# A change to a kernel

A Trainium2 kernel in raw Bass. Each change is traced through the code before it is run; then its result is given, and at the end why.

## The inputs

From the reference program:

~~~python
D_MODEL = 1024
BATCH = 1
SEQ = 512
DEPTH = 2
DEC_BATCH = 1
DEC_SEQ = 32
PAST_LEN = 1024
CHUNK = 64
Q_BLOCK = 128
N_MEM = 256
EPS = 1e-6
NEG_BIG = -1e30
EXP_CLIP = 80.0
FOX_HEADS = 8
FOX_DIM = 64
FOX_BIAS_INIT = 2.0
MLA_HEADS = 4
MLA_Q_RANK = 384
MLA_KV_RANK = 256
MLA_NOPE = 128
MLA_ROPE = 64
MLA_V = 128
ROPE_THETA = 10000.0
HG_HEADS = 4
HG_DK = 128
HG_DV = 128
X_HEADS = 4
X_DIM = 128
D_FF = 4 * D_MODEL
N_BRANCH = 3
BRANCH_W = 512
IN_SIZES = (FOX_HEADS * FOX_DIM, FOX_HEADS * FOX_DIM, FOX_HEADS * FOX_DIM, FOX_HEADS,
            MLA_Q_RANK, MLA_KV_RANK, MLA_ROPE,
            HG_HEADS * HG_DK, HG_HEADS * HG_DK, HG_HEADS * HG_DV, HG_HEADS * HG_DV,
            D_MODEL, D_MODEL, D_MODEL)
D_IN = sum(IN_SIZES)
kernel_name = 'hybrid_streaming_encoder_step'
~~~

The reference program's inputs, by name, type and shape:

~~~text
x_prompt: float32 [1, 512, 1024]
x_sample: float32 [1, 32, 1024]
cache_fox_k: float32 [2, 1, 1024, 8, 64]
cache_fox_v: float32 [2, 1, 1024, 8, 64]
cache_fox_logf: float32 [2, 1, 1024, 8]
cache_mla_ckv: float32 [2, 1, 1024, 256]
cache_mla_kpe: float32 [2, 1, 1024, 64]
state_hgrn: float32 [2, 1, 4, 128, 128]
cache_mem_k: float32 [2, 1, 256, 4, 128]
cache_mem_v: float32 [2, 1, 256, 4, 128]
mem_prompt: float32 [1, 256, 1024]
w_in: float32 [2, 1024, 7368]
b_fox: float32 [2, 8]
g_mla_q: float32 [2, 384]
w_mla_uq: float32 [2, 384, 768]
g_mla_kv: float32 [2, 256]
w_mla_ukv: float32 [2, 256, 1024]
g_hgrn_out: float32 [2, 128]
lb_hgrn: float32 [2, 512]
w_branch: float32 [2, 3, 512, 1024]
w_out: float32 [2, 1024, 1024]
w_xq: float32 [2, 1024, 512]
w_mem_k: float32 [2, 1024, 512]
w_mem_v: float32 [2, 1024, 512]
w_xo: float32 [2, 512, 1024]
w_up: float32 [2, 1024, 4096]
w_down: float32 [2, 4096, 1024]
g_norm: float32 [2, 6, 1024]
~~~

## The kernel

This version passes the check below. Parts that the changes do not touch are left out, as marked.

~~~python
from contextlib import ExitStack
import numpy as np
import concourse.bass as bass
from concourse import mybir
F32 = mybir.dt.float32
F32R = mybir.dt.float32r
U8 = mybir.dt.uint8
ALU = mybir.AluOpType
ACT = mybir.ActivationFunctionType
AX = mybir.AxisListType
P = 128
D_MODEL, SEQ, DEPTH, DEC_SEQ, PAST_LEN = 1024, 512, 2, 32, 1024
CHUNK, N_MEM, EPS, NEG_BIG, EXP_CLIP = 64, 256, 1e-6, -1e30, 80.0
FOX_HEADS, FOX_DIM = 8, 64
MLA_HEADS, MLA_Q_RANK, MLA_KV_RANK, MLA_NOPE, MLA_ROPE, MLA_V = 4, 384, 256, 128, 64, 128
ROPE_THETA = 10000.0
HG_HEADS, HG_DIM = 4, 128
X_HEADS, X_DIM = 4, 128
D_FF = 4 * D_MODEL
NT = SEQ + DEC_SEQ
HALF = NT // 2
TB = SEQ // P
KT = D_MODEL // P
# ... lines 24 to 29 left out
MLP_GROUPS = D_FF // D_MODEL
# ... lines 31 to 37 left out
K_ID, K_ONES, K_CAUSAL, K_CHUNK, K_SAMPLE, K_ROT = 0, 128, 256, 384, 512, 544
K_COS, K_SIN, K_RESET, K_SEL = 672, 672 + NT, 672 + 2 * NT, 672 + 3 * NT
K_HEAD = K_SEL + 256
K_END = K_HEAD + FOX_HEADS
# ... lines 42 to 47 stand in the diff
class Turns:
    def __init__(self):
        self.fills, self.uses, self.of, self.layer = {}, {}, {}, None
    def add(self, bank, name, parts=1):
# ... lines 52 to 66 left out
def weight_slots():
# ... lines 68 to 86 left out
    w_in(C_HF, 4, "hf"), w_in(C_HG, 4, "hg"), w_in(C_HQ, 4, "hq"), w_in(C_HI, 4, "hi")
# ... lines 88 to 94 left out
    for g in range(MLP_GROUPS):
# ... lines 96 to 115 left out
def plan_layer(t, count, layer):
    t.layer = layer
    def gemm(*names):
        for n in names:
            if n in THIRDS:
                t.add(THIRDS[n][0], (n, 0)), t.add(THIRDS[n][1], (n, 1))
                continue
            t.add(f"G{count['g'] % 2}", n)
            count["g"] += 1
# ... lines 125 to 130 left out
        for tb in range(TB + 1):
# ... lines 132 to 160 left out
    def branch(b, memory=False):
        for j in range(KT // 2):
# ... lines 163 to 166 left out
            for i in MEMORY_AT.get((b, j), ()):
                gemm(memory_name(i))
    stat(0)
    gemm(*[("fq", n) for n in range(4)], *[("fk", n) for n in range(4)], ("ff", 0), *[("fv", n) for n in range(4)])
    tokens("fk")
    for tb in range(TB + 1):
# ... lines 173 to 176 left out
    for g in range(2):
# ... lines 178 to 180 left out
        if g == 0:
            gemm(*[("foxs", 1, "KT", j) for j in range(4)])
# ... lines 183 to 188 left out
    gemm(*[("cq", n) for n in range(QT)])
    gemm(("ckv", 0))
    stat(1)
    gemm(*[("ckv", n) for n in range(1, MT)], ("kpe", 0))
# ... lines 193 to 195 left out
    gemm(*[("qn", h) for h in range(4)], ("qpe", 0), ("qpe", 1))
# ... lines 197 to 201 left out
    for h in range(4):
        gemm(("kn", h))
    for tb in range(TB):
        gemm(("vm", tb))
# ... lines 206 to 209 left out
    branch(1)
    gemm(*[(k, n) for k in ("hf", "hg", "hq", "hi") for n in range(4)])
    gate("hi"), gate("hi 2")
# ... lines 213 to 220 stand in the diff
                tr(("hg", "O", h - 1)), tr(("hg", "Os", h - 1))
            if h < HG_HEADS and lv in HG_GATE_AT:
                a = HG_GATE_AT.index(lv)
                t.add(("A0", "A1")[a], (("gate", 2, HG_GATE + h), a))
        if h < HG_HEADS:
            tr(("hg", "kdT", h)), tr(("hg", "kdTs", h))
        if h == HG_HEADS - 1:
            gate("kd")
    gate("hg")
    gemm(*[("hg", "feat", f) for f in range(4)])
    branch(2, memory=True)
    for n in range(KT):
        gemm(("out", n), *[memory_name(i) for i in MEMORY_AT.get(("out", n), ())])
# ... lines 234 to 238 left out
    gemm(*[("xq", n) for n in range(4)])
# ... lines 240 to 242 left out
    gemm(*[("xo", n) for n in range(KT)])
    stat(5)
    stat(6)
    for g in range(MLP_GROUPS):
        gemm(*[("up", g, n) for n in range(KT)])
        if g == MLP_GROUPS - 1 and layer + 1 < DEPTH:
            tr(("vec",))
        gemm(*[("down", g, n) for n in range(KT)])
# ... lines 251 to 264 left out
def hybrid_encoder(nc, A, O):
    with ExitStack() as ctx:
# ... lines 267 to 284 left out
        masks = sb("level_masks", [P, NL, P], U8)
# ... lines 286 to 292 left out
        acc_rs = sb("square_sum_and_rs", [P, 2, NT])
        acc, rs, PT = acc_rs[:, 0, :], acc_rs[:, 1, :], acc_rs
        eg = sb("gate_exp", [P, 2, NT])
# ... lines 296 to 303 left out
        R = alternatives(
# ... lines 305 to 314 left out
            [("hgap0", [P, 2176], F32), ("ho_tok", [P, TB, 512], F32), ("hsq", [P, HG_DIM], F32),
             ("hST", [P, TB, P], F32), ("hAT", [P, 2, TB, P], F32),
             ("hATs", [DEC_SEQ, 2, DEC_SEQ], F32), ("hkdT", [P, TB, P], F32), ("hkdTs", [DEC_SEQ, P], F32),
             ("hS0", [P, HG_HEADS, P], F32), ("hSf", [P, HG_HEADS, P], F32),
# ... lines 319 to 322 left out
        S = alternatives(
# ... lines 324 to 329 left out
            [("ckv", [P, MT, NT], F32), ("wukv", [P, MT, 1024], F32),
             ("qn", [P, 4, NT], F32), ("qpe", [P, 2, NT], F32), ("kn", [P, 4, SEQ], F32),
# ... lines 332 to 340 left out
            [("hq", [P, 4, NT], F32), ("hf", [P, 4, NT], F32), ("hk", [P, 4, NT], F32), ("hg", [P, 4, NT], F32),
             ("hv", [P, TB, 512], F32), ("hv_s", [DEC_SEQ, 512], F32), ("ho_s", [DEC_SEQ, 512], F32),
             ("hE", [P, 2, NT], F32)],
# ... lines 344 to 358 left out
        BANK = {"G0": psum[:, 0:2, :], "G1": psum[:, 2:4, :], "A0": psum[:, 4, :], "A1": psum[:, 5, :],
                "T": psum[:, 6, :], "O": psum[:, 7, :]}
        SCORES = psum[:, 4:7, :].rearrange("p a b -> p (a b)")
        ident, ones = cst[:, K_ID:K_ID + P], cst[:, K_ONES:K_ONES + P]
# ... lines 363 to 368 stand in the diff
        high_split, weights_split = sem("high_split"), sem("weights_split")
        vector_chain, scalar_chain = sem("vector_chain"), sem("scalar_chain")
        square_ready, square_sum_ready, rs_ready = sem("square_ready"), sem("square_sum_ready"), sem("rs_ready")
# ... lines 372 to 376 left out
        hl_diff, hl_exp, hl_scaled = sem("hl_diff"), sem("hl_exp"), sem("hl_scaled")
        hd_diff, hd_exp, hd_scaled = sem("hd_diff"), sem("hd_exp"), sem("hd_scaled")
        zeros_ready = sem("zeros_ready")
        sigmoid_ready = sem("sigmoid_ready")
        r_hi_ready, r_lo_ready = sem("r_hi_ready"), sem("r_lo_ready")
# ... lines 382 to 393 left out
        PER_LAYER = [
            (square_ready, sum(NORMS)), (square_sum_ready, len(NORMS) - len(PE_SUMS)), (rs_ready, len(NORMS)),
            (h32_ready, KT), (h_hi_ready, H_PARTS), (h_lo_ready, H_PARTS), (x_ready, 3 * KT),
            (cqn_ready, 1), (rope_ready, 3), (row_max, 68), (sample_probs, 4), (o_hi_ready, 19),
# ... lines 398 to 404 stand in the diff
            (DMA["out"], 32), (DMA["x_out"], 16), (DMA["x_back"], 16)]
        def since(s, n):
            return n + layer_now[0] * next(per for of, per in PER_LAYER if of is s)
# ... lines 408 to 410 left out
        def filled(eng, name, part=None, l=None):
            bank, fills, _, parts = turn(name, l)
            eng.wait_ge(FILLED[bank], fills + (parts if part is None else part))
# ... lines 414 to 416 left out
        def bank_free(pe, name):
            bank, _, uses, _ = turn(name)
            if uses:
                pe.wait_ge(EMPTIED[bank], uses)
            return BANK[bank]
        def bank_of(name):
            return BANK[turn(name)[0]]
        def one_bank(bank):
            return bank[:, 0, :] if len(bank.shape) == 3 else bank
        def fill_sem(name):
            return FILLED[turn(name)[0]]
# ... lines 428 to 431 left out
        def pieces(name):
            if name in THIRDS:
                return [((name, a), bank_of((name, a))[:, 0:HALF], slice(a * HALF, (a + 1) * HALF)) for a in range(2)]
# ... lines 435 to 441 left out
        def g_tile(name, rows=P):
            return bank_of(name)[0:rows, :, 0:HALF]
# ... lines 444 to 521 left out
                                    w_hi[:, at % SPLIT, :].bitcast(F32), ALU.subtract).then_inc(weights_split, 1)
        def level_view(tile, lv):
            w = 2 * LEVELS[lv]
            return tile[:, 0:SEQ if w > DEC_SEQ else NT].rearrange("p (b w) -> p b w", w=w)
# ... lines 526 to 532 stand in the diff
            emptied(pool, ("br", 1, KT - 1)), emptied(pool, ("br", 1, KT - 2))
            nc.gpsimd.memset(R["hAT"][:, :, :, :], 0.0).then_inc(zeros_ready, 1)
# ... lines 535 to 544 stand in the diff
        def pool_layer(pool, l):
            for s in range(N_SLOTS):
                if not SLOT_OF["gate", 2, HG_GATE] <= s < SLOT_OF["gate", 2, HG_GATE + HG_HEADS]:
                    split_slot(pool, l, s)
# ... lines 549 to 558 left out
        def gemm(pe, name, hi, lo, cols=(0, NT), wait_h=None, wait_r=None):
            G = bank_free(pe, name)
            whi, wlo = slot_weights(pe, name)
            kt = whi.shape[1]
            n = cols[1] - cols[0]
            parts = [(0, HALF), (HALF, NT)] if n == NT else [cols]
            order = [(k, a) for a in range(len(parts)) for k in range(kt)]
            if wait_h is not None or wait_r is not None:
                order = [(k, a) for k in range(kt) for a in range(len(parts))]
            for k, a in order:
                c0, c1 = parts[a]
                if a == 0 and wait_h is not None:
                    pe.wait_ge(h_lo_ready, since(h_lo_ready, wait_h + k + 1))
                if a == 0 and wait_r is not None:
                    pe.wait_ge(r_lo_ready, since(r_lo_ready, wait_r + k + 1))
                dst = G[:, a, 0:c1 - c0]
                pe.matmul(dst, whi[:, k, :], hi[:, k, c0:c1], start=k == 0, stop=False)
                pe.matmul(dst, whi[:, k, :], lo[:, k, c0:c1], start=False, stop=False)
                last = pe.matmul(dst, wlo[:, k, :], hi[:, k, c0:c1], start=False, stop=k == kt - 1)
            last.then_inc(fill_sem(name), 1)
        SQUARES = {0: S["sqx"], 4: sq, 6: sq}
        def square_tile(pe, k, t):
            pe.wait_ge(square_ready, since(square_ready, SQ0[k] + t + 1))
            for a in range(2):
                name = ("stat", k, a)
                dst = bank_free(pe, name) if t == 0 else bank_of(name)
                last = pe.matmul(dst[:, 0:HALF], ones, SQUARES[k][:, t, a * HALF:(a + 1) * HALF],
                                 start=t == 0, stop=t == KT - 1)
                if t == KT - 1:
                    last.then_inc(fill_sem(name), 1)
        def norm_products(pe, k, names, hi, lo, base):
            banks, split = [], []
            for name in names:
                banks.append(bank_free(pe, name))
                split.append(slot_weights(pe, name))
            for t in range(KT):
                pe.wait_ge(h_lo_ready, since(h_lo_ready, base + t + 1))
                for name, G, (whi, wlo) in zip(names, banks, split):
# ... lines 597 to 602 left out
                    if t == KT - 1:
                        last.then_inc(fill_sem(name), 1)
# ... lines 605 to 608 left out
        def half_product(pe, name, a, hi, lo):
# ... lines 610 to 616 left out
            last.then_inc(fill_sem((name, a)), 1)
# ... lines 618 to 623 left out
        def stat(pe, k):
            pe.wait_ge(square_sum_ready, since(square_sum_ready, k + 1 - sum(j < k for j in PE_SUMS)))
            for a in range(2):
                dst = bank_free(pe, ("stat", k, a))
                pe.matmul(dst[:, 0:HALF], ones, acc[:, a * HALF:(a + 1) * HALF], start=True, stop=True) \
                    .then_inc(fill_sem(("stat", k, a)), 1)
        def transposes(pe, name, pieces):
# ... lines 631 to 634 left out
            last.then_inc(fill_sem(name), 1)
# ... lines 636 to 638 left out
        def tokens(pe, kind, tiles):
            for tb in range(TB + 1):
# ... lines 641 to 647 left out
                last.then_inc(fill_sem((kind, "tok", tb)), 1)
        def attention(pe, kind, scores, values, dv, prepare):
            units = prompt_units(HEADS[kind])
            for i in range(len(units) + 3):
                if i < len(units):
                    qb, h = units[i]
                    dst = bank_free(pe, (kind, "S", i))[:, 0:keys(kind, qb)]
                    scores(pe, qb, h, dst).then_inc(fill_sem((kind, "S", i)), 1)
# ... lines 656 to 660 left out
                if i >= 3:
# ... lines 662 to 670 left out
                    last.then_inc(fill_sem(name), 1)
# ... lines 672 to 674 left out
        def sample_transposes(pe, kind, n_keys):
            Ps, _ = SBUF_P[kind]
            pe.wait_ge(sample_probs, since(sample_probs, SPROB[kind]))
            for j, b0 in enumerate(range(0, n_keys, 512)):
# ... lines 679 to 683 left out
                last.then_inc(fill_sem((kind, "PT", j)), 1)
# ... lines 685 to 701 left out
        def branch(pe, b):
            if b < 2:
                emptied(pe, (("fox", "mla")[b], "feat", 3))
            for n in range(0, KT, 2):
                gemm(pe, ("br", b, n), r_hi, r_lo, wait_r=0 if (b, n) == (2, 0) else None)
# ... lines 707 to 715 left out
        def pe_fox(pe):
# ... lines 717 to 722 left out
            gemm(pe, ("ff", 0), h_hi, h_lo, wait_h=H0)
# ... lines 724 to 728 left out
            for tb in range(TB + 1):
                c0, c1 = (P * tb, P * tb + P) if tb < TB else (SEQ, NT)
                name = ("flogf", tb)
                pe.matmul(bank_free(pe, name)[0:c1 - c0, 0:FOX_HEADS], S["flogT"][:, c0:c1],
                          ident[0:FOX_HEADS, 0:FOX_HEADS], start=True, stop=True).then_inc(fill_sem(name), 1)
# ... lines 734 to 736 left out
            for j in range(2):
# ... lines 738 to 742 left out
                last.then_inc(fill_sem(name), 1)
# ... lines 744 to 752 left out
            def cached_keys(name):
                _, g, _, j = name
                f, half = j // 2, j % 2
# ... lines 756 to 759 left out
            for g in range(2):
# ... lines 761 to 763 left out
                for bank, c0, c1 in chunks(("A0", "A1", "T")):
# ... lines 765 to 773 left out
                    last.then_inc(fill_sem((kind, "S", bank)), 1)
# ... lines 775 to 789 left out
                last.then_inc(fill_sem((kind, "PV")), 1)
# ... lines 791 to 793 left out
        def rot(pe, j, tile):
            for a in range(2):
                name = ("rot", j, a)
                pe.matmul(bank_free(pe, name)[:, 0:HALF], cst[:, K_ROT:K_ROT + P], tile[:, a * HALF:(a + 1) * HALF],
                          start=True, stop=True).then_inc(fill_sem(name), 1)
        def pe_mla(pe):
# ... lines 800 to 814 left out
            for n in range(6):
                name = ("qn", n) if n < 4 else ("qpe", n - 4)
                G = bank_free(pe, name)
# ... lines 818 to 823 left out
                last.then_inc(fill_sem(name), 1)
# ... lines 825 to 833 left out
            for h in range(4):
                G = bank_free(pe, ("kn", h))
# ... lines 836 to 838 left out
                last.then_inc(fill_sem(("kn", h)), 1)
            for tb in range(TB):
                G = bank_free(pe, ("vm", tb))
# ... lines 842 to 845 left out
                last.then_inc(fill_sem(("vm", tb)), 1)
# ... lines 847 to 853 left out
            def latent(name):
                kind = name[1]
                if kind == "ckvT":
                    c, half = name[2] // 2, name[2] % 2
# ... lines 858 to 864 left out
                else:
                    emptied(pe, ("mlas", "wukT", 0)), emptied(pe, ("mlas", "wukT", 1))
                    dst = one_bank(bank_free(pe, name))
                    for c in range(MT):
                        for h in range(4):
                            last = pe.matmul(dst[:, P * c + 32 * h:P * c + 32 * h + 32],
                                             R["wukT"][:, h, P * c:P * c + P], qn[:, h, SEQ:NT], start=True, stop=True)
                    last.then_inc(fill_sem(name), 1)
            attention(pe, "mla", scores, lambda b, h: vm[:, b, P * h:P * h + P], MLA_V, latent)
            emptied(pe, ("mlas", "qabs"))
            for bank, c0, c1 in chunks(("A0", "A1", "T")):
                dst = bank_free(pe, ("mlas", "S", bank))
                old = c0 < PAST_LEN
                for c in range(MT):
                    k = R["ckvT"][:, c, c0:c1] if old else ckv[:, c, SEQ:NT]
                    pe.matmul(dst[:, 0:c1 - c0], R["qabs"][:, c, :], k, start=c == 0, stop=c == MT - 1)
                for j in range(4):
                    r = 64 * (j % 2)
                    k = R["kpeT"][r:r + 64, c0:c1] if old else kpe[r:r + 64, SEQ:NT]
                    last = pe.matmul(dst[32 * j:32 * j + 32, 0:c1 - c0], qpe[r:r + 64, j // 2, SEQ:NT], k,
                                     start=False, stop=True, skip_group_check=True)
                last.then_inc(fill_sem(("mlas", "S", bank)), 1)
            gate_product(pe, ("mlas", "S"))
            sample_transposes(pe, "mlas", CACHED)
            dst = bank_free(pe, ("mlas", "PV"))
# ... lines 890 to 895 left out
            last.then_inc(fill_sem(("mlas", "PV")), 1)
            gate_product(pe, ("mlas", "PV"))
            emptied(pe, ("mlas", "PV"))
            dst = bank_free(pe, ("mlas", "o"))
# ... lines 900 to 903 left out
            last.then_inc(fill_sem(("mlas", "o")), 1)
            to_features(pe, "mla")
            branch(pe, 1)
        def pe_hgrn(pe):
            hq, lc, hk = S["hq"], S["hf"], S["hk"]
            for kind in ("hf", "hg", "hq", "hi"):
                for n in range(4):
                    gemm(pe, (kind, n), h_hi, h_lo)
            gate_product(pe, "hi"), gate_product(pe, "hi 2")
            emptied(pe, ("hi", 3)), emptied(pe, ("hi", 2))
# ... lines 914 to 934 stand in the diff
                for tb in range(TB):
                    last = pe.matmul(dst[:, P * tb:P * tb + P], R["hkdT"][:, tb, :], S["hv"][:, tb, P * h:P * h + P],
                                     start=True, stop=True)
                last.then_inc(fill_sem(("hg", "U", h)), 1)
                dst = bank_free(pe, ("hg", "Us", h))
                pe.matmul(dst[:, 0:P], R["hkdTs"][:, :], S["hv_s"][:, P * h:P * h + P], start=True, stop=True) \
                    .then_inc(fill_sem(("hg", "Us", h)), 1)
            def outputs(h):
                emptied(pe, ("hgA", h, NL - 1))
                emptied(pe, ("hg", "U", h))
                dst = bank_free(pe, ("hg", "O", h))
# ... lines 946 to 952 left out
                last.then_inc(fill_sem(("hg", "O", h)), 1)
                if h == 0:
                    pe.wait_ge(DMA["state"], since(DMA["state"], 16))
                dst = bank_free(pe, ("hg", "Os", h))
                pe.matmul(dst[0:DEC_SEQ, 0:P], R["hATs"][:, h % 2, :], S["hv_s"][:, P * h:P * h + P],
                          start=True, stop=False)
                pe.matmul(dst[0:DEC_SEQ, 0:P], R["hqd"][:, SEQ:NT], R["hS0"][:, h, :], start=False, stop=True) \
                    .then_inc(fill_sem(("hg", "Os", h)), 1)
            for h in range(HG_HEADS + 1):
                for lv in range(NL):
                    if h < HG_HEADS:
# ... lines 964 to 968 left out
                    if h < HG_HEADS and lv in HG_GATE_AT:
                        half_product(pe, ("gate", 2, HG_GATE + h), HG_GATE_AT.index(lv), h_hi, h_lo)
                if h < HG_HEADS:
# ... lines 972 to 974 left out
                    transposes(pe, ("hg", "kdTs", h), [(kd[:, SEQ:NT], 0)])
                if h == HG_HEADS - 1:
                    gate_product(pe, "kd")
            gate_product(pe, "hg")
            for f in range(4):
                emptied(pe, ("hg", "O", f)), emptied(pe, ("hg", "Os", f))
                name = ("hg", "feat", f)
                G = bank_free(pe, name)
                for tb in range(TB):
                    pe.transpose(G[:, 0, P * tb:P * tb + P], R["ho_tok"][:, tb, P * f:P * f + P], ident)
                pe.transpose(G[:, 1, 0:DEC_SEQ], S["ho_s"][:, P * f:P * f + P], ident[0:DEC_SEQ, 0:DEC_SEQ]) \
                    .then_inc(fill_sem(name), 1)
            branch(pe, 2)
        def pe_layer(pe):
# ... lines 989 to 991 left out
            for n in range(KT):
                gemm(pe, ("out", n), h_hi, h_lo, wait_h=MERGED if n == 0 else None)
# ... lines 994 to 1019 left out
            last.then_inc(fill_sem(("xs", "S", "A0")), 1)
# ... lines 1021 to 1026 left out
            last.then_inc(fill_sem(("xs", "PV")), 1)
# ... lines 1028 to 1032 left out
            for g in range(MLP_GROUPS):
# ... lines 1034 to 1040 left out
                for n in range(KT):
                    gemm(pe, ("down", g, n), r_hi, r_lo, wait_r=4 + g * KT if n == 0 else None)
            stat(pe, 7)
        def act_code():
# ... lines 1045 to 1053 left out
            def rs_of(act, k, features):
# ... lines 1055 to 1060 left out
                exp(rs, acc, scale=-0.5).then_inc(rs_ready, 1)
# ... lines 1062 to 1111 left out
                            scale=SCALE[kind], accum_out=rsum[:, i:i + 1]).then_inc(empty_sem((kind, "S", i)), 1)
# ... lines 1113 to 1118 left out
            def sample(act, kind, n_keys, o_out, prepared=()):
# ... lines 1120 to 1130 left out
                for j, c0 in enumerate(range(0, n_keys, 512)):
# ... lines 1132 to 1137 left out
                    else:
                        copy(PTs[0:DEC_SEQ, 4 * j, :], bank_of(name)[0:DEC_SEQ, 0:P]).then_inc(empty_sem(name), 1)
# ... lines 1140 to 1149 left out
            def o_high(act, kind):
                copy(r_hi[:, 0:4, SEQ:NT], O_S[kind][:, :, :]).then_inc(o_hi_ready, 1)
                for f in range(4):
                    name = (kind, "feat", f)
                    filled(act, name)
                    copy(r_hi[:, f, 0:SEQ], bank_of(name)).then_inc(o_hi_ready, 1)
# ... lines 1156 to 1160 left out
            def sigmoid(act, name, e):
# ... lines 1162 to 1166 left out
                exp(e, e, scale=-1.0).then_inc(sigmoid_ready, 1)
            def memory_keep(act, at):
                for i in MEMORY_AT.get(at, ()):
# ... lines 1170 to 1172 left out
                    copy(tile[:, name[1], :], bank_of(name)[:, 0, 0:N_MEM]).then_inc(empty_sem(name), 1)
# ... lines 1174 to 1235 left out
            def act_mla(act, l):
# ... lines 1237 to 1255 left out
                for kind, tile in (("kn", S["kn"]), ("vm", S["vm"])):
                    for m in range(4):
                        filled(act, (kind, m))
                        copy(tile[:, m, :], bank_of((kind, m))[:, 0, :]).then_inc(empty_sem((kind, m)), 1)
# ... lines 1260 to 1274 left out
            def act_hgrn(act, l):
                hf, hk, hE = S["hf"], S["hk"], S["hE"]
# ... lines 1277 to 1291 left out
                for h in range(HG_HEADS):
# ... lines 1293 to 1301 left out
                    exp(hk[:, h, :], te, scale=-1.0).then_inc(hz_scalar, 1)
# ... lines 1303 to 1306 left out
                def keep_kd(h):
                    name = ("hg", "kdT", h)
                    filled(act, name)
                    copy(R["hkdT"][:, :, :], bank_of(name).rearrange("p (b c) -> p b c", b=TB)) \
# ... lines 1311 to 1313 left out
                    copy(R["hkdTs"][:, :], bank_of(name)[0:DEC_SEQ, 0:P]).then_inc(empty_sem(name), 1)
                def output_blocks(h):
                    prompt, new = ("hg", "O", h), ("hg", "Os", h)
                    return [(bank_of(prompt)[:, P * tb:P * tb + P], P) for tb in range(TB)] + \
                        [(bank_of(new)[0:DEC_SEQ, 0:P], DEC_SEQ)]
# ... lines 1319 to 1337 left out
                            chain(ins)
                        else:
                            ins.then_inc(empty_sem(("hg", "O" if tb < TB else "Os", h)), 1)
                for h in range(HG_HEADS):
# ... lines 1342 to 1348 stand in the diff
                        if h and lv == 1:
                            keep_kd(h - 1)
                        if lv == 2:
                            sigmoids(act, 2, *((HG_GATE + h - 1,) if h else (0, 1)))
# ... lines 1353 to 1358 left out
                        if lv == 5:
                            act.wait_ge(hd_diff, since(hd_diff, h + 1))
                            chain(exp(R["hqd"][:, :], hf[:, h, :]))
                            chain(exp(R["hkd"][:, :], R["hkd"][:, :], scale=-1.0))
                            lcp = hf[:, h, 0:SEQ].rearrange("p (b w) -> p b w", w=P)
                            chain(exp(small[:, 16:16 + TB], lcp[:, :, P - 1]))
                            exp(small[:, 16 + TB:17 + TB], hf[:, h, NT - 1:NT]).then_inc(hd_exp, 1)
                keep_kd(HG_HEADS - 1)
                output_squares(HG_HEADS - 1), output_scales(HG_HEADS - 1)
                keep_outputs(HG_HEADS - 1)
                sigmoids(act, 2, 5, 6)
                emptied(act, ("hg", "Us", HG_HEADS - 1))
# ... lines 1371 to 1375 left out
                for f in range(4):
                    emptied(act, ("hg", "feat", f))
                    copy(r_hi[:, f, :], hE[:, f % 2, :]).then_inc(r_hi_ready, 1)
# ... lines 1379 to 1412 left out
            def act_mlp(act):
                for g in range(MLP_GROUPS):
                    for m in range(KT):
# ... lines 1416 to 1420 left out
                        nc.scalar.activation(r_hi[:, m, :], S["t1"][:, m % 2, :], ACT.Square).then_inc(r_hi_ready, 1)
# ... lines 1422 to 1438 left out
        def dve_code():
# ... lines 1440 to 1460 left out
            def x_low(v, t, base, gcol, hi, lo, l):
                v.wait_ge(h_hi_ready, since(h_hi_ready, base + t + 1))
                V.scalar_tensor_tensor(lo[:, t, :], x[:, t, :], gT(gcol + t, gcol + t + 1, l), hi[:, t, :].bitcast(F32),
                                       ALU.mult, ALU.subtract).then_inc(h_lo_ready, 1)
            def post(v, k, gcol, tmp, *then):
                v.wait_ge(rs_ready, since(rs_ready, k + 1))
                for t in range(KT + 2):
                    if t < KT:
                        n[0] += 1
                        V.scalar_tensor_tensor(tmp[:, t, :], U[:, t, :], gT(gcol + t, gcol + t + 1), rs,
                                               ALU.mult, ALU.mult).then_inc(vector_chain, 1)
# ... lines 1472 to 1476 left out
            def to_tokens(v, kind, prompt, sample, cols):
                for tb in range(TB + 1):
# ... lines 1479 to 1481 left out
                    V.tensor_copy(dst, bank_of(name)[0:dst.shape[0], 0:cols]).then_inc(empty_sem(name), 1)
# ... lines 1483 to 1554 left out
            def merge(v, b):
                for m in range(KT):
                    v.wait_ge(sigmoid_ready, since(sigmoid_ready, GATE0[b] + m + 1))
                    name, g = ("br", b, m), GT[:, m, :]
                    filled(v, name)
                    if b == 0:
                        V.tensor_tensor(both(U[:, m, :]), g_tile(name), both(g), ALU.mult).then_inc(empty_sem(name), 1)
# ... lines 1562 to 1569 left out
            def vectors(v, l):
                name = ("vec",)
                filled(v, name)
                V.tensor_copy(gT_both[:, l, 0:V_ROWS], bank_of(name)[:, 0:V_ROWS]).then_inc(empty_sem(name), 1)
# ... lines 1574 to 1588 left out
            def h_parts(v):
                for t in range(KT + 1):
# ... lines 1591 to 1596 left out
                    if t < KT:
                        V.scalar_tensor_tensor(U[:, t, :], x[:, t, :], gT(V_NORM + t, V_NORM + t + 1), rs,
                                               ALU.mult, ALU.mult).then_inc(h32_ready, 1)
# ... lines 1600 to 1616 left out
            def dve_fox(v):
# ... lines 1618 to 1620 left out
                V.scalar_tensor_tensor(e0, flog, -1.0, flog, ALU.mult, ALU.max).then_inc(ff_vector, 1)
# ... lines 1622 to 1644 left out
                for j in range(2):
# ... lines 1646 to 1648 left out
                    V.tensor_tensor_scan(ncums[:, 512 * j:512 * j + 512], e0[:, 0:512], bank_of(name)[0:FOX_HEADS, :],
                                         init, ALU.mult, ALU.subtract).then_inc(empty_sem(name), 1)
                    emptied(v, name)
                V.tensor_tensor_scan(ncums[:, PAST_LEN:CACHED], e0[:, 0:DEC_SEQ], flog[:, SEQ:NT],
                                     ncums[:, PAST_LEN - 1:PAST_LEN], ALU.mult, ALU.subtract).then_inc(ncum_ready, 1)
# ... lines 1654 to 1662 left out
            def rope(v, j, tile):
                t = eg[:, 0, :]
                for a in range(2):
# ... lines 1666 to 1668 left out
                    V.tensor_tensor(t[:, c], bank_of(name)[:, 0:HALF], SIN[:, c], ALU.mult).then_inc(empty_sem(name), 1)
# ... lines 1670 to 1700 left out
            def dve_hgrn(v):
                hq, hf, hk, hg, hE = S["hq"], S["hf"], S["hk"], S["hg"], S["hE"]
                ta, tb_, tc, td, te = eg[:, 0, :], eg[:, 1, :], acc, rs, hE[:, 0, :]
                for h in range(HG_HEADS):
                    z = hf[:, h, :]
                    emptied(v, ("hf", h))
                    step(v, V.scalar_tensor_tensor(ta, z, -1.0, z, ALU.mult, ALU.max))
                    V.tensor_scalar(tc, z, -1.0, EXP_CLIP, ALU.mult, ALU.min).then_inc(hz_vector, 1)
                    v.wait_ge(hz_scalar, since(hz_scalar, 2 + 2 * h))
                    lb, one_less = small[:, 24 + h:25 + h], small[:, 28 + h:29 + h]
                    step(v, V.tensor_scalar(tc, tc, lb, 1.0, ALU.mult, ALU.add))
                    step(v, V.tensor_scalar(td, tc, SMALL, 1.0, ALU.mult, ALU.max))
# ... lines 1713 to 1717 left out
                    step(v, V.tensor_scalar(hk[:, h, :], hk[:, h, :], one_less, None, ALU.mult))
# ... lines 1719 to 1721 left out
                    V.tensor_tensor_scan(te, cst[:, K_RESET:K_RESET + NT], z, 0.0, ALU.mult, ALU.add) \
# ... lines 1723 to 1727 left out
                AT, ATs = R["hAT"], R["hATs"]
                items = [(h, lv) for h in range(HG_HEADS) for lv in range(len(LEVELS))]
                def scale(i):
# ... lines 1731 to 1747 stand in the diff
                    ins = V.copy_predicated(AT[:, h % 2, :, :], mask, G[:, 0, :].rearrange("p (b t) -> p b t", b=TB))
                    if lv == NL - 1 or LEVELS[lv] < DEC_SEQ:
                        ins = V.copy_predicated(ATs[:, h % 2, :], masks[0:DEC_SEQ, lv, 0:DEC_SEQ],
                                                G[0:DEC_SEQ, 1, 0:DEC_SEQ])
# ... lines 1752 to 1755 left out
                def decay_differences(h):
                    kd, lc = R["hkd"], hf[:, h, :]
                    if h:
                        filled(v, ("hg", "kdT", h - 1)), filled(v, ("hg", "kdTs", h - 1))
                    ends = lc[:, 0:SEQ].rearrange("p (b w) -> p b w", w=P)
                    V.tensor_tensor(kd[:, 0:SEQ].rearrange("p (b w) -> p b w", w=P), ends,
                                    ends[:, :, P - 1:P].to_broadcast([P, TB, P]), ALU.subtract)
                    V.tensor_scalar(kd[:, SEQ:NT], lc[:, SEQ:NT], lc[:, NT - 1:NT], None, ALU.subtract) \
                        .then_inc(hd_diff, 1)
                def decay_scale(h):
                    v.wait_ge(hd_exp, since(hd_exp, h + 1))
                    V.tensor_tensor(R["hqd"][:, :], hq[:, h, :], R["hqd"][:, :], ALU.mult)
                    V.tensor_tensor(R["hkd"][:, :], hk[:, h, :], R["hkd"][:, :], ALU.mult).then_inc(hd_scaled, 1)
                def states(h):
                    name = ("hg", "U", h)
                    filled(v, name)
                    bank, ST = bank_of(name), R["hST"]
                    step(v, V.tensor_copy(ST[:, 0, :], bank[:, 0:P]))
                    for tb in range(1, TB - 1):
                        step(v, V.scalar_tensor_tensor(ST[:, tb, :], ST[:, tb - 1, :], small[:, 16 + tb:17 + tb],
                                                       bank[:, P * tb:P * tb + P], ALU.mult, ALU.add))
                    V.scalar_tensor_tensor(R["hSf"][:, h, :], ST[:, TB - 2, :], small[:, 15 + TB:16 + TB],
                                           bank[:, P * (TB - 1):P * TB], ALU.mult, ALU.add) \
                        .then_inc(empty_sem(name), 1)
                def new_state(h):
                    filled(v, ("hg", "Os", h))
                    name = ("hg", "Us", h)
                    filled(v, name)
                    V.scalar_tensor_tensor(R["hS0"][:, h, :], R["hS0"][:, h, :], small[:, 16 + TB:17 + TB],
                                           bank_of(name)[:, 0:P], ALU.mult, ALU.add).then_inc(empty_sem(name), 1)
# ... lines 1786 to 1797 stand in the diff
                    if h and lv == HG_STEP_U + 1:
                        states(h - 1)
                    if h and lv == HG_STEP_O + 1:
                        new_state(h - 1)
                    if lv == 4:
                        decay_differences(h)
                    if lv == len(LEVELS) - 1:
                        decay_scale(h)
                h = HG_HEADS - 1
                choose(h, len(LEVELS) - 1)
# ... lines 1808 to 1814 left out
                v.wait_ge(sigmoid_ready, since(sigmoid_ready, 2 * KT + HG_HEADS))
                for f in range(5):
                    if f < 4:
# ... lines 1818 to 1821 left out
                        V.scalar_tensor_tensor(hE[:, f % 2, :], bank_of(name).rearrange("p a n -> p (a n)")[:, 0:NT],
                                               gT(V_HG, V_HG + 1), hg[:, f, :], ALU.mult, ALU.mult) \
                            .then_inc(empty_sem(name), 1)
                    if f:
                        t = f - 1
                        v.wait_ge(r_hi_ready, since(r_hi_ready, t + 1))
                        V.tensor_tensor(r_lo[:, t, :], hE[:, t % 2, :], r_hi[:, t, :].bitcast(F32), ALU.subtract) \
                            .then_inc(r_lo_ready, 1)
                merge(v, 2)
            def dve_cross(v):
                low(v, KT - 1, MERGED, U)
                square_sum(v, 3, sq)
                for kind, tile in (("memk", S["mk_tok"]), ("memv", S["mv_tok"])):
                    for b in range(MB):
                        name = (kind, "tok", b)
                        filled(v, name)
                        V.tensor_copy(tile[:, b, :], bank_of(name)).then_inc(empty_sem(name), 1)
# ... lines 1839 to 1851 left out
            def dve_mlp(v):
                v.wait_ge(DMA["out"], since(DMA["out"], 32))
                v.wait_ge(rs_ready, since(rs_ready, 7))
                for g in range(MLP_GROUPS):
                    for m in range(KT + 1):
                        i = g * KT + m
                        if m < KT:
                            t1 = S["t1"][:, m % 2, :]
                            if i >= 2:
                                v.wait_ge(r_hi_ready, since(r_hi_ready, 4 + i - 1))
                            for part, src, c in pieces(("up", g, m)):
                                filled(v, part)
                                V.scalar_tensor_tensor(like(t1[:, c], src), src, 0.0, like(rs[:, c], src),
                                                       ALU.max, ALU.mult).then_inc(empty_sem(part), 1)
                        if m:
                            v.wait_ge(r_hi_ready, since(r_hi_ready, 4 + i))
# ... lines 1868 to 1932 left out
        def _(pe):
            layer_now[0] = "in"
            pe.wait_ge(ident_loaded, 16)
            for j, (tb, c) in enumerate(x_pieces()):
# ... lines 1937 to 1944 left out
                last.then_inc(fill_sem(("x", j)), 1)
# ... lines 1946 to 1949 left out
            for c in range(2):
# ... lines 1951 to 1953 left out
                for tb in range(TB + 1):
# ... lines 1955 to 1959 left out
                    last.then_inc(fill_sem(name), 1)
        @block.scalar
        def _(act):
# ... lines 1963 to 1975 left out
            for c in range(2):
                for tb in range(TB + 1):
# ... lines 1978 to 1980 left out
                    nc.scalar.copy(dst, bank_of(name)[0:dst.shape[0], :]).then_inc(empty_sem(name), 1)
        @block.vector
        def _(v):
# ... lines 1984 to 1998 left out
            nc.vector.tensor_copy(masks[:, :, :], S["mask32"][:, :, :]).then_inc(vector_chain, 1)
# ... lines 2000 to 2007 left out
_OUTS = {
    "y_prompt": (1, SEQ, D_MODEL), "y_sample": (1, DEC_SEQ, D_MODEL),
    "p_fox_k": (DEPTH, 1, SEQ, FOX_HEADS, FOX_DIM), "p_fox_v": (DEPTH, 1, SEQ, FOX_HEADS, FOX_DIM),
    "p_fox_logf": (DEPTH, 1, SEQ, FOX_HEADS), "p_mla_ckv": (DEPTH, 1, SEQ, MLA_KV_RANK),
    "p_mla_kpe": (DEPTH, 1, SEQ, MLA_ROPE), "p_hgrn_state": (DEPTH, 1, HG_HEADS, HG_DIM, HG_DIM),
# ... lines 2013 to 2015 left out
    "s_mla_kpe": (DEPTH, 1, DEC_SEQ, MLA_ROPE), "s_hgrn_state": (DEPTH, 1, HG_HEADS, HG_DIM, HG_DIM),
}
def shape_constants():
# ... lines 2019 to 2026 left out
    half = MLA_ROPE // 2
    for m in range(P):
        if m % MLA_ROPE < half:
            c[m + half, K_ROT + m] = -1.0
        else:
            c[m - half, K_ROT + m] = 1.0
    freq = np.float32(ROPE_THETA) ** (-np.arange(half, dtype=np.float32) / np.float32(half))
    pos = np.concatenate([np.arange(SEQ), PAST_LEN + np.arange(DEC_SEQ)]).astype(np.float32)
    ang = (pos[None, :] * freq[:, None]).astype(np.float32)
    c[:, K_COS:K_COS + NT] = np.tile(np.cos(ang), (P // half, 1))
    c[:, K_SIN:K_SIN + NT] = np.tile(np.sin(ang), (P // half, 1))
# ... lines 2038 to 2040 left out
            c[4 * g + h, K_SEL + P * g + 32 * h:K_SEL + P * g + 32 * h + 32] = 1.0
    for h in range(FOX_HEADS):
        c[[h, LOW_ROWS + h], K_HEAD + h] = 1.0
    masks = np.zeros((P, NL, P), np.float32)
# ... lines 2045 to 2050 stand in the diff
        select[l, :, 1:l + 1] = 1.0
    return {"constants": c, "level_masks": masks, "lb_select": select}
def kernel(**inputs):
    import numpy as _np
# ... lines 2055 to 2061 left out
    for name, a in given.items():
        arrays[f"in_{name}"] = a
        A[name] = nc.dram_tensor(f"in_{name}", a.shape, _mybir.dt.from_np(a.dtype), kind="ExternalInput").ap()
    for name, shape in _OUTS.items():
# ... lines 2066 to 2069 left out
~~~

## The check

Each version is built for the chip and then run in the instruction-level simulator with its race detector on. The run must end, and the outputs must be finite and agree with the reference within bounds. A version can fail by a data race, a semaphore race, a deadlock, NaN or inf, wrong values, a read of memory that it has not written, or a refusal by the build. The simulator fills memory that was never written with NaN and refuses most reads of bytes that still belong to an earlier tile. The race detector takes semaphore waits and drains, with what follows from them, as order. Queue order serves between TensorE's matmuls and transposes, except in the row-tile case below; on another engine it does not order a compute instruction's write after an earlier compute instruction's read, whatever the distance. It also counts as data races, when nothing orders them, two engines on one PSUM bank and 32-partition quadrant, reads included; two matmuls from different row tiles of one tiling mode into one bank and quadrant; and two Pool instructions in which different Q7 cores both read or both write the same 16 partitions, the cores being counted from each operand's start partition. A wait on an engine's compute instruction covers its earlier compute instructions. Most reads of SBUF or PSUM bytes last written under another tensor's name are refused, padding included.

## Change 1, to the kernel above

~~~diff
--- before.py
+++ after.py
@@ -42,6 +42,7 @@
 V_NORM, V_CQ, V_CKV, V_HG, V_LB, V_ROWS = 0, 48, 51, 53, 54, 62
 LEVELS = [64, 32, 16, 8, 4, 2, 1]
 NL = len(LEVELS) + 1
+WIDE = 3
 LOW_ROWS = 32
 BIG, SMALL = 2.0 ** 60, 2.0 ** -60
 assert PAST_LEN % CHUNK == 0 and DEC_SEQ <= CHUNK
@@ -213,8 +214,8 @@
     tokens("hi")
     for h in range(HG_HEADS + 1):
         for lv in range(NL):
-            if h < HG_HEADS:
-                gemm(("hgA", h, lv))
+            if h < HG_HEADS and (lv == 0 or lv >= WIDE):
+                gemm(("hgA", h, max(lv, WIDE - 1)))
             if h and lv == HG_STEP_U:
                 t.add("A0", ("hg", "U", h - 1)), t.add("A1", ("hg", "Us", h - 1))
             if h and lv == HG_STEP_O:
@@ -363,6 +364,7 @@
         COS, SIN = cst[:, K_COS:K_COS + NT], cst[:, K_SIN:K_SIN + NT]
         SEL = cst[0:FOX_HEADS, K_SEL:K_SEL + 256]
         sq = R["sq"]
+        RING = [S["hE"][:, 0, :], S["hE"][:, 1, :], eg[:, 0, :], eg[:, 1, :], acc, rs]
         FILLED = {b: sem(f"filled_{b}") for b in BANK}
         EMPTIED = {b: sem(f"emptied_{b}") for b in BANK}
         raw_arrived = [sem(f"raw_arrived_{r}") for r in range(RAW)]
@@ -398,7 +400,7 @@
             (ff_vector, 2), (ff_scalar, 1), (ncum_ready, 1), (hz_vector, 1 + 3 * HG_HEADS),
             (hz_scalar, 1 + 2 * HG_HEADS), (hl_diff, HG_HEADS * len(LEVELS)), (hl_exp, HG_HEADS * len(LEVELS)),
             (hl_scaled, HG_HEADS * len(LEVELS)), (hd_diff, HG_HEADS), (hd_exp, HG_HEADS), (hd_scaled, HG_HEADS),
-            (zeros_ready, 4), (sigmoid_ready, 4 + 3 * KT), (r_hi_ready, 4 + MLP_GROUPS * KT),
+            (zeros_ready, 2), (sigmoid_ready, 4 + 3 * KT), (r_hi_ready, 4 + MLP_GROUPS * KT),
             (r_lo_ready, 4 + MLP_GROUPS * KT), (DMA["vecs"], VECS), (DMA["columns"], 32), (DMA["state"], 16), (DMA["foxc"], 64),
             (DMA["wuq"], 32 * QT), (DMA["wukv"], 16), (DMA["mlac"], 48), (DMA["mem"], 16), (DMA["xsc"], 32),
             (DMA["clogf"], 16), (DMA["k_out"], 32), (DMA["v_out"], 64), (DMA["ckv_out"], 64), (DMA["mem_out"], 32),
@@ -526,7 +528,7 @@
         def hg_difference(eng, i):
             h, lv = i // len(LEVELS), i % len(LEVELS)
             half = LEVELS[lv]
-            e, w = level_view(S["hE"][:, i % 2, :], lv), level_view(S["hf"][:, h, :], lv)
+            e, w = level_view(RING[i % len(RING)], lv), level_view(S["hf"][:, h, :], lv)
             eng.tensor_tensor(e, w, w[:, :, half - 1:half].to_broadcast(list(e.shape)), ALU.subtract) \
                 .then_inc(hl_diff, 1)
         def pool_hgrn(pool, l):
@@ -535,10 +537,12 @@
             nc.gpsimd.memset(R["hATs"][:, :, :], 0.0).then_inc(zeros_ready, 1)
             split_slot(pool, l, SLOT_OF["gate", 2, HG_GATE])
             pool.wait_ge(hz_vector, since(hz_vector, 1 + 3 * HG_HEADS))
-            nc.gpsimd.memset(eg[:, :, :], 0.0).then_inc(zeros_ready, 1)
-            nc.gpsimd.memset(acc_rs[:, :, :], 0.0).then_inc(zeros_ready, 1)
             for i in range(2, HG_HEADS * len(LEVELS)):
-                pool.wait_ge(hl_scaled, since(hl_scaled, i - 1))
+                if i < 4:
+                    pool.wait_ge(hl_scaled, since(hl_scaled, i - 1))
+                if i >= len(RING):
+                    h, lv = divmod(i - len(RING), len(LEVELS))
+                    filled(pool, ("hgA", h, max(lv, WIDE - 1)))
                 hg_difference(nc.gpsimd, i)
                 if i % len(LEVELS) == len(LEVELS) - 1 and i // len(LEVELS) < HG_HEADS - 1:
                     split_slot(pool, l, SLOT_OF["gate", 2, HG_GATE + 1 + i // len(LEVELS)])
@@ -914,21 +918,28 @@
             tokens(pe, "hi", [R["hviT"][:, n, :] for n in range(4)])
             emptied(pe, ("hi", "tok", TB)), emptied(pe, ("hi", "tok", TB - 1))
             def products(h, lv):
-                name = ("hgA", h, lv)
-                G = bank_free(pe, name)
+                name = ("hgA", h, max(lv, WIDE - 1))
+                G = bank_free(pe, name) if lv == 0 or lv >= WIDE else bank_of(name)
                 diagonal = lv == NL - 1
                 if not diagonal:
                     i = h * len(LEVELS) + lv
                     pe.wait_ge(hl_scaled, since(hl_scaled, i + 1))
-                    q, k = eg[:, i % 2, :], acc_rs[:, i % 2, :]
+                    q = k = RING[i % len(RING)]
                 else:
                     q, k = hq[:, h, :], hk[:, h, :]
-                for tb in range(TB):
+                if lv < WIDE:
+                    w = LEVELS[lv]
+                    for s0 in range(0, SEQ, 2 * w):
+                        r = s0 % P
+                        last = pe.matmul(G[r:r + w, 0, s0 + w:s0 + 2 * w], k[:, s0:s0 + w], q[:, s0 + w:s0 + 2 * w],
+                                         start=True, stop=True)
+                for tb in range(TB if lv >= WIDE else 0):
                     last = pe.matmul(G[:, 0, P * tb:P * tb + P], k[:, P * tb:P * tb + P], q[:, P * tb:P * tb + P],
                                      start=True, stop=True)
                 if diagonal or LEVELS[lv] < DEC_SEQ:
                     last = pe.matmul(G[0:DEC_SEQ, 1, 0:DEC_SEQ], k[:, SEQ:NT], q[:, SEQ:NT], start=True, stop=True)
-                last.then_inc(fill_sem(name), 1)
+                if lv >= WIDE - 1:
+                    last.then_inc(fill_sem(name), 1)
             def state_updates(h):
                 emptied(pe, ("hg", "kdTs", h)), emptied(pe, ("hg", "kdT", h))
                 dst = bank_free(pe, ("hg", "U", h))
@@ -1342,7 +1353,7 @@
                     for lv, half in enumerate(LEVELS):
                         i = h * len(LEVELS) + lv
                         n_tok = SEQ if 2 * half > DEC_SEQ else NT
-                        e = hE[:, i % 2, 0:n_tok].rearrange("p (b w) -> p b w", w=2 * half)
+                        e = RING[i % len(RING)][:, 0:n_tok].rearrange("p (b w) -> p b w", w=2 * half)
                         act.wait_ge(hl_diff, since(hl_diff, i + 1))
                         chain(exp(e[:, :, half:], e[:, :, half:]))
                         exp(e[:, :, 0:half], e[:, :, 0:half], scale=-1.0).then_inc(hl_exp, 1)
@@ -1731,17 +1742,14 @@
                     h, lv = items[i]
                     half = LEVELS[lv]
                     v.wait_ge(hl_exp, since(hl_exp, i + 1))
-                    if i >= 2:
-                        filled(v, ("hgA", *items[i - 2]))
-                    e = level_view(hE[:, i % 2, :], lv)
-                    V.tensor_tensor(level_view(eg[:, i % 2, :], lv)[:, :, half:],
-                                    level_view(hq[:, h, :], lv)[:, :, half:], e[:, :, half:], ALU.mult)
-                    V.tensor_tensor(level_view(acc_rs[:, i % 2, :], lv)[:, :, 0:half], level_view(hk[:, h, :], lv)[:, :, 0:half],
+                    e = level_view(RING[i % len(RING)], lv)
+                    V.tensor_tensor(e[:, :, half:], level_view(hq[:, h, :], lv)[:, :, half:], e[:, :, half:], ALU.mult)
+                    V.tensor_tensor(e[:, :, 0:half], level_view(hk[:, h, :], lv)[:, :, 0:half],
                                     e[:, :, 0:half], ALU.mult).then_inc(hl_scaled, 1)
                 def choose(h, lv):
                     name = ("hgA", h, lv)
                     filled(v, name)
-                    if lv:
+                    if lv >= WIDE:
                         emptied(v, ("hgA", h, lv - 1))
                     G = bank_of(name)
                     mask = masks[:, lv, :].unsqueeze(1).to_broadcast([P, TB, P])
@@ -1786,12 +1794,12 @@
                 hg_difference(V, 0), hg_difference(V, 1)
                 gate(v, "hi"), gate(v, "hi 2")
                 to_tokens(v, "hi", S["hv"], S["hv_s"], 512)
-                v.wait_ge(zeros_ready, since(zeros_ready, 4))
+                v.wait_ge(zeros_ready, since(zeros_ready, 2))
                 for i, (h, lv) in enumerate(items):
                     scale(i)
-                    if lv:
+                    if lv >= WIDE:
                         choose(h, lv - 1)
-                    elif h:
+                    elif h and lv == 0:
                         choose(h - 1, len(LEVELS) - 1)
                         choose(h - 1, NL - 1)
                         between(h - 1)
@@ -2045,6 +2053,7 @@
     s, t = i[:, None], i[None, :]
     for n, w in enumerate(LEVELS):
         masks[:, n, :] = (s // (2 * w) == t // (2 * w)) & (s % (2 * w) < w) & (t % (2 * w) >= w)
+    masks[:, WIDE - 1, :] = masks[:, 0:WIDE, :].max(axis=1)
     masks[:, NL - 1, :] = s == t
     select = np.zeros((DEPTH, P, DEPTH), np.float32)
     for l in range(DEPTH):
~~~

### Trace

**Step 1. The hunks in order.**
- `WIDE = 3` at module level.
- `plan_layer`: per head, turns ("hgA",h,2),(h,3)..(h,7) instead of lv 0..7, on G0/G1.
- `RING`: six [P, NT] views, namely hE0, hE1, eg0, eg1, acc, rs.
- `zeros_ready` goes from 4 to 2 per layer.
- `hg_difference`: writes `RING[i % 6]`.
- `pool_hgrn`: the memsets of eg and acc_rs go; the `hl_scaled` wait stays only for i<4; a `filled` wait comes for i>=6.
- `products`: one bank for lv 0..2, small matmuls there, q and k are one buffer.
- ACT: exponentials in place on RING.
- `scale`: in place on RING, `filled` removed.
- `choose`: `emptied` only for lv>=3; loop calls from lv 3.
- `masks[:, 2, :]` becomes the union of masks 0..2.

**Step 2. Turn counts.** The plan gives a turn at lv 0 named (h,2), then at lv 3..7: six per head, an even number like the old eight, and every engine looks turns up by name. In `products`, lv 0 calls `bank_free`, lv 1 and 2 use `bank_of`, and `if lv >= WIDE - 1:` fills once, at lv 2, then at 3..7. That is six fills. Choose runs for (h,2) at lv 3, 3,4,5 at lv 4,5,6, and (h-1,6),(h-1,7) at the next head's lv 0: six empties. The empty increment itself is in left-out lines 1752 to 1755; the printed change does not touch it. The turns added between lv 0 and lv 2 that are printed go to A0, A1 or `tr`, not to `gemm`.

**Step 3. The small matmuls.** lv 0, w=64: s0=0,128,256,384, r=0, output rows 0:64, columns s0+64:s0+128. lv 1, w=32: s0=0,64,..., r is 0 or 64. lv 2, w=16: s0=0,32,..., r is 0,32,64,96. All starts are at 0/32/64/96, as the Trainium skill's TensorE page asks of a column tile. Stationary is [128,w], moving [128,w], output [w,w], inside bank 0 of the pair. Contraction is 128 rows each time, so no two use different row tiles. Each has `start=True, stop=True`. Does a later start wipe an earlier product? The PSUM page says first_mm clears bits, not data, over bank and quadrants; nothing accumulates here, so the earlier products stay.

**Step 4. Which values are chosen.** In a block of 128: lv 0 gives rows 0:64, columns 64:128; lv 1 rows 0:32, columns 32:64 and rows 64:96, columns 96:128; lv 2 rows 32j:32j+16, columns 32j+16:32j+32. These are disjoint, and equal to the union mask with s on rows and t on columns. The sample part: lv 2 alone satisfies `LEVELS[lv] < DEC_SEQ`, writing G[0:32,1,0:32]. The union mask on [0:32,0:32] has no contribution from masks 0 and 1, whose t starts at 64 and 32, so it equals mask 2. Each selected position holds k of a lower half times q of an upper half, which is the wanted product.

**Step 5. Unselected PSUM bytes.** `copy_predicated` reads all of G[:,0,:], including positions not written in this turn. Could they be unwritten? A gemm writes only columns 0:272. But `("kn", m)` and `("vm", m)` are copied from `bank_of((kind, m))[:, 0, :]`, all 512 columns and 128 rows, by four consecutive turns each over G0 and G1, before HGRN in layer 0. So the bytes are written, under the one psum tensor, and the mask drops them.

**Step 6. Unselected products at lv>=3.** With q=k, a 128x128 block also multiplies q by q and k by k. Differences make both exponentials at most 1 (the decay sums fall), so these are finite, and masks drop them. Formerly zeros and stale data stood there; zeros are no longer needed. For lv>=2, 2·half<=32, so difference, exp and scale all cover NT columns, and lv>=2 reads SEQ:NT. lv 0 and 1 read only 0:SEQ, which is what they write.

**Step 7. First ring trips.** V writes i=0,1 into hE0, hE1. Pool i=2 writes eg0 after `hz_vector` 13 and hl_scaled 1; i=3 eg1; i=4 acc; i=5 rs with no more wait. Are earlier V and ACT uses of acc, rs finished? hz_vector 13 is at V's last counted step of the last head, after V's `hz_scalar` wait and after its uses of ta, tc, td; Pool i=4 also follows hl_scaled 2, a V instruction behind the whole first part, `gate` and `to_tokens` of "hi". A wait covers V's earlier instructions. Closed.

**Step 8. hl_diff increments.** V raises it to 2, Pool from 3. Pool's first follows hl_scaled>=1, whose scale(0) sits behind both V differences, so no wait can be met by different increments.

**Step 9. Reuse of a slot.** i=6: i-6=0, waits for (0,2), filled at the last lv 2 matmul, which covers lv 0. i=7: lv 1, same. i=8: (0,2), i=9: (0,3). i=14: i-6=8, head 1 lv 1, waits (1,2). i=27: i-6=21, head 3 lv 0, waits (3,2). PE's fill follows hl_scaled, hence ACT's and V's accesses of that slot. Then Pool's hl_diff orders ACT, hl_exp orders V, hl_scaled orders PE. In `scale` the removed `filled` protected separate q and k buffers that no longer exist; the in-place write is ordered by this chain.

**Step 10. Can it lock?** Pool at 7h+6 needs (h,2), which needs differences up to 7h+2 only, and PE's bank freed by choose(h-1,6), done by V after scale(7h). scale(7h) needs difference 7h, which needs (h-1,2). V reaches choose(h,2) at lv 3, after scale(7h+3). Pool's difference 7h+3 waits for (h-1,4), already ahead of it. (h,3) needs the bank of (h-1,7), emptied at lv 0. For the gate slots: head h+1's split follows difference 7h+6, before head h+1 needs it. HG_STEP_U, HG_STEP_O and lines 964 to 968 are left out; the plan puts hgA before them within a level, and V's removed chooses only remove blocking.

**Step 11. Dropped orderings.** choose(h,0), choose(h,1) also ordered V after PE's lv 0 and 1. hAT[h%2] was read by outputs(h-2); V's `new_state` waits on ("hg","Os",h-2) in head h-1. hqd and hkd writes in head h come after hd_diff at lv 4, where choose(h,3) still waits. After the loop V writes hE after feat fills, which PE issues behind all products. zeros_ready: two memsets left, wait 2, table 2. These close.

**Step 12. Weighing.** No fault was met. The riskiest new access is Pool's difference over a slot PE reads as both operands; `filled(pool, ("hgA", h, max(lv, WIDE - 1)))` closes it. The remaining doubt lies in left-out step positions. The forecast is a pass.

Verdict before the run: it passes the check (chance of passing: 88 in 100).

### Result

The version passed the check.

## Why change 1 passed

A near version failed with a semaphore race:

~~~text
SemaphoreRace: Pool (I-1052) increments semaphore 135:hl_diff from 2 to 3 and is not ordered after Activation (I-22610)'s wait for it >= 1, which can be met by DVE (I-25463) (incremented it to 1) and also by this update: on hardware the wait may pass after either.
~~~

From that version to this one:

~~~diff
--- before.py
+++ after.py
@@ -539,4 +539,6 @@
             pool.wait_ge(hz_vector, since(hz_vector, 1 + 3 * HG_HEADS))
             for i in range(2, HG_HEADS * len(LEVELS)):
+                if i < 4:
+                    pool.wait_ge(hl_scaled, since(hl_scaled, i - 1))
                 if i >= len(RING):
                     h, lv = divmod(i - len(RING), len(LEVELS))
~~~

The place easiest to break is Pool's first difference, i=2. DVE raises `hl_diff` to 1 and 2, Pool raises it from there, and Activation waits for `hl_diff` at i + 1.

The kept lines `if i < 4:` and `pool.wait_ge(hl_scaled, since(hl_scaled, i - 1))` hold it. `hl_scaled` >= 1 comes from `scale(0)`, which waits for `hl_exp` >= 1. Activation raises that only after its own wait for `hl_diff` >= 1. `scale(0)` also stands behind both DVE differences. At i=3, `hl_scaled` >= 2 covers Activation's wait for >= 2 in the same way. The layer's later increments all come from Pool.

The near version lacks exactly these two lines. There the last wait before i=2 is the one on `hz_vector`, and the message reports Pool's step from 2 to 3 as unordered after Activation's wait for >= 1, which DVE or Pool could then meet. The deciding rule is the message's own and the check's: an increment that a wait did not count but that could meet it in place of one it counted, ordered neither after that wait nor after the increments it counted, is a semaphore race.

From i=6, `filled(pool, ("hgA", h, max(lv, WIDE - 1)))` guards slot reuse, since the fill follows the products, and so their `hl_scaled` waits. A version without that line was not run.

On a chip. No chip run of this version is shown, and a pass in the simulator leaves that open.

The trace in hindsight. The forecast was right. Step 8 decided the semaphore question: it names the kept `hl_scaled` wait and `scale(0)` behind both DVE differences. That order after the counted increments is enough; the link through `hl_exp` to Activation's wait, a chain that step 9 uses, is a second one. Step 9's trips recount correctly: 14 - 6 = 8 is head 1 lv 1, and 27 - 6 = 21 is head 3 lv 0.

One detail of step 11 is wrong: not all `hkd` writes of a head come after `hd_diff`, since `decay_differences` writes `hkd` itself and raises `hd_diff` with its last write. Its conclusion stands, because `choose(h, 3)` comes before `decay_differences(h)` at lv 4.

Step 2 rests partly on the unseen empty increment, step 7 on the unseen place of the last `hz_vector` increment, and step 10 on the unseen `HG_STEP_U` and `HG_STEP_O`. The run settles these for the simulator only. Step 12 ranks slot reuse first, whereas the near version broke at the first trips.

To carry over. When a per-trip wait is thinned because a deeper ring no longer needs it, check whether its first trips also order one engine's semaphore increments after another engine's increments or after the waits those earlier increments serve.
